# A change to a kernel

A Trainium2 kernel in raw Bass for eight cores. Each change is traced through the code before it is run; then its result is given, and at the end why.

## The inputs

From the reference program:

~~~python
D_MODEL = 2048
BATCH = 1
SEQ = 16384
DEPTH = 1
DEC_BATCH = 4
DEC_SEQ = 2048
PAST_LEN = 128
ATTN_WIDTH = D_MODEL // 2
HEAD_DIM = 64
N_HEADS = ATTN_WIDTH // HEAD_DIM
POOL_WIDTH = D_MODEL - ATTN_WIDTH
POOL_WINDOWS = (2, 4, 8, 16)
N_POOL_GROUPS = len(POOL_WINDOWS)
POOL_GROUP = POOL_WIDTH // N_POOL_GROUPS
DILATED_PATTERNS = ((128, 1), (512, 4), (2048, 16))
D_FF = 4 * D_MODEL
IN_WIDTH = 3 * ATTN_WIDTH + POOL_WIDTH
EPS = 1e-6
NEG = -1e30
kernel_name = "hybrid_dilated_attn_multiscale_pool_encoder"
def setup_inputs(seed: int = 0) -> dict:
    key = jax.random.key(seed)
    ks = jax.random.split(key, 11)
    f32 = jnp.float32
    x_prompt = jax.random.normal(ks[0], (BATCH, SEQ, D_MODEL), f32)
    x_sample = jax.random.normal(ks[1], (DEC_BATCH, DEC_SEQ, D_MODEL), f32)
    ln1_g = 1.0 + 0.02 * jax.random.normal(ks[2], (DEPTH, D_MODEL), f32)
    w_in = jax.random.normal(ks[3], (DEPTH, D_MODEL, IN_WIDTH), f32) * D_MODEL ** -0.5
    pool_w = jax.random.normal(ks[4], (DEPTH, N_POOL_GROUPS, POOL_GROUP, POOL_GROUP), f32) * POOL_GROUP ** -0.5
    pool_scale = 1.0 + 0.1 * jax.random.normal(ks[5], (DEPTH, POOL_WIDTH), f32)
    w_out = jax.random.normal(ks[6], (DEPTH, D_MODEL, D_MODEL), f32) * D_MODEL ** -0.5
    ln2_g = 1.0 + 0.02 * jax.random.normal(ks[7], (DEPTH, D_MODEL), f32)
    w1 = jax.random.normal(ks[8], (DEPTH, D_MODEL, D_FF), f32) * D_MODEL ** -0.5
    w2 = jax.random.normal(ks[9], (DEPTH, D_FF, D_MODEL), f32) * D_FF ** -0.5
    final_g = 1.0 + 0.02 * jax.random.normal(ks[10], (D_MODEL,), f32)
    return {"x_prompt": x_prompt, "x_sample": x_sample, "ln1_g": ln1_g, "w_in": w_in,
            "pool_w": pool_w, "pool_scale": pool_scale, "w_out": w_out, "ln2_g": ln2_g,
            "w1": w1, "w2": w2, "final_g": final_g}
~~~

## The kernel

This version passes the check below. Parts that the changes do not touch are left out, as marked.

~~~python
import contextlib
import numpy as np
import concourse.bass as bass
import concourse.mybir as mybir
from concourse.bass_utils import run_bass_kernel_spmd
F32 = mybir.dt.float32
BF16 = mybir.dt.bfloat16
U8 = mybir.dt.uint8
AF = mybir.ActivationFunctionType
ALU = mybir.AluOpType
D = 2048
DFF = 8192
EPS = 1e-6
NCORES = 8
KB = 1024
NREG = 7168
SEQ = [2, 3, 4, 5, 6, 7, 0, 1, 8, 9]
UNIT_ROW = (0, 1024, 4096)
HOME = {0: 0, 1: 1024, 2: 2048, 3: 5120, 4: 6144}
ROW_R2, ROW_L3 = 3072, 4096
NSTEP = 96
NSTEPS = 3 * NSTEP
LAG = 3
NPAIR = 24
KINDS = (16, 1, 4)
def step_of(i):
    u, r = divmod(i, NSTEP)
    hp, st = divmod(r, 12)
    return u, hp, st, KINDS[st % 3], st // 3
WEIGHT = {"K": 8, "Q": 8, "V": 8, "U": 8, "OP": 8, "F1": 8, "F2": 8, "MX": 2, "UH": 2, "S2": 2, "SF": 2}
def spread(dense, first, end, rest):
# ... lines 32 to 34 left out
    for ev in dense:
        out.append(ev)
        done += WEIGHT.get(ev[0], 0)
        while k < len(space) and done * (sum(space) + 1) >= due * total:
            out.append(("AT", first + k))
            k += 1
            due += space[k] if k < len(space) else 0
    assert k == len(space), (first, k)
    return out
def stage_projection():
    evs = [("X", 0, c) for c in range(4)] + [("X", 1, 0), ("X", 1, 1)]
    def keys(s, following):
        for m in range(8):
            evs.extend([("K", s, m, 0), ("K", s, m, 1)])
            if m == 3:
                evs.extend([("S", s), ("R", s)])
                if s == 9:
                    evs.append(("SH",))
            if m % 2 == 1 and following and (s or m in (3, 5)):
                evs.append(("X", s + 1, m // 2 if s else (m + 1) // 2))
    def values(s, following):
        for j in range(4):
            for n in range(2):
                evs.extend([("V", s, j, n, 0), ("V", s, j, n, 1)])
            if following:
                evs.append(("X", s + 1, j))
    def queries(u):
        for m in range(8):
            for half in range(2):
                evs.extend([("Q", u, m, half, 0), ("Q", u, m, half, 1)])
    keys(0, True)
    keys(1, False)
    queries(0)
    values(0, False)
    values(1, True)
    for s in range(2, 10):
        own_end = s < 6 and s % 2 == 1
        keys(s, s < 9 and not own_end)
        if own_end:
            queries(s // 2)
        values(s, own_end)
        if s == 8:
            evs.append(("XH",))
    evs.append(("END",))
    return evs
def stage_pooling():
    evs, pool = [("UH", m) for m in range(8)], []
    for G in range(12):
        u, g = divmod(G, 4)
        tiles = [(0, 0), (1, 0), (0, 1), (1, 1)] if u and not g else [(0, 0), (0, 1), (1, 0), (1, 1)]
        for n, (mm, half) in enumerate(tiles):
            while pool and pool[0][1] <= 2 * G + mm - 2:
                evs.append(pool.pop(0))
            for p in range(2):
                evs.append(("U", u, 2 * g + mm, half, p))
                if pool:
                    evs.append(pool.pop(0))
            mixing = ("MX", G - 2, 1, n) if n < 2 else ("MX", G - 1, 0, n - 2)
            if mixing[1] >= 0:
                while any(po[1] <= 2 * mixing[1] + 1 for po in pool):
                    evs.append(pool.pop(0))
                evs.append(mixing)
            if pool:
                evs.append(pool.pop(0))
            if half:
                pool += [("PO", 2 * G + mm, lvl) for lvl in range(g + 2)]
    return evs, pool
def stage_unit(u):
    a, last = [], None
    for m in range(16):
        for half in range(2):
            a.append(("OP", u, m, half, 0))
            if last:
                a.append(("SQ1", u) + last)
            a.append(("OP", u, m, half, 1))
            last = (m, half)
            if u == 0 and m in (2, 3):
                a.append(("MX", 11, m - 2, half))
    a.append(("SQ1", u) + last)
    fn = [("FN", u - 1, m, half) for m in range(16) for half in range(2)] if u else []
    for hf in range(2):
        for f in range(32):
            for half in range(2):
                a += [("F1", u, 32 * hf + f, half, 0), ("F1", u, 32 * hf + f, half, 1)]
                if fn and f >= 8 and not hf:
                    a.append(fn.pop(0))
            if not hf and f == 5:
                a += [("S2", u, 0), ("S2", u, 1)]
        last = None
        for m in range(16):
            for half in range(2):
                for p in range(4):
                    a.append(("F2", u, hf, m, half, p))
                    if p == 1 and hf and last:
                        a.append(("SQ2", u) + last)
                last = (m, half)
        if hf:
            a += [("SQ2", u) + last, ("SF", u, 0), ("SF", u, 1)]
    return a
PRE = 4
def program_order():
    p1 = stage_projection()
    pb, pool = stage_pooling()
    out = p1 + pb[:16] + spread(pb[16:], 0, NSTEP, 4)
    at = NSTEP
    for k in range(PRE):
        out.append(("AT", at + k))
        if k < 2:
            out.append(("MX", 10, 1, k))
        out += pool[2 * k:2 * k + 2]
    out += pool[2 * PRE:]
    at += PRE
    for u in range(3):
        d = stage_unit(u)
        end = (u + 2) * NSTEP + LAG if u < 2 else at
        if end > at:
            out += spread(d[:-50], at, end, 2) + d[-50:]
            at = end
        else:
            out += d
    return out, len(p1)
ORDER, P1_LEN = program_order()
SPLIT = {"K": 2, "Q": 2, "V": 2, "U": 2, "OP": 2, "F1": 2, "F2": 4}
ON_ACT = ("V", "S", "R", "SH", "MX", "F1", "S2", "SF")
ON_DVE = ("K", "Q", "UH", "U", "OP", "F2")
def group_of(ev):
    return ev[:-1] if ev[0] in SPLIT else ev
def count_groups():
    no, bk, before, evicted = {}, {}, {}, {}
    turn = {}
    n = {"act": 0, "dve": 0}
    for pos, ev in enumerate(ORDER):
        if ev[0] not in ON_ACT and ev[0] not in ON_DVE:
            continue
        g = group_of(ev)
        if g not in no:
            no[g] = len(no)
            bk[g] = no[g] % 8 if pos < P1_LEN else 6 + no[g] % 2
            before[g] = turn.get(bk[g])
            e = "act" if ev[0] in ON_ACT else "dve"
            n[e] += 1
            evicted[g] = (e, n[e])
            turn[bk[g]] = evicted[g]
        if pos < P1_LEN:
            end1 = (len(no), dict(n))
    return no, bk, before, evicted, end1
NO, BANK, BEFORE, EVICTED, END1 = count_groups()
def count_x():
    uses = {}
    for pos, ev in enumerate(ORDER):
        g = group_of(ev)
        if ev[0] in ("OP", "F2", "FN") and g not in uses:
            uses[g] = len(uses)
    return uses
NXB = 5
XUSE = count_x()
def count_w():
    tiles, first, last = {}, {}, {}
    for pos, ev in enumerate(ORDER):
        keys = []
        if ev[0] == "OP":
            keys = [("WO", ev[1], ev[2])]
        elif ev[0] == "F1":
            keys = [("W1", ev[1], ev[2])]
        elif ev[0] == "F2":
            keys = [("W2", ev[1], ev[2], ev[3], c) for c in range(2)]
        for k in keys:
            if k not in tiles:
                tiles[k] = len(tiles)
            last[tiles[k]] = NO[group_of(ev)] + 1
    return tiles, last
NWR = 6
WNO, WLAST = count_w()
WLIST = list(WNO)
def k_stores(s):
    return sum(2 if t in (4, 5) else 1 for t in range(s))
def v_copies(s, j):
    per = (0, 0, 1, 1, 1, 1, 2, 2, 0, 0)
    return sum(4 * per[t] for t in range(s)) + per[s] * j
def sums_of(t):
    return 8 * (t // 8) + max(t % 8, 1)
def v_stores(vt):
    return sum(1 for t in range(vt % 2, vt, 2) if t // 4 not in (6, 7))
class Engine:
    def __init__(self, e):
        self.e, self.seen = e, {}
    def wait_ge(self, s, v):
        if v > 0 and self.seen.get(s.name, 0) < v:
            self.seen[s.name] = v
            self.e.wait_ge(s, v)
def build_program():
    nc = bass.Bass("TRN2", target_bir_lowering=False)
    def din(name, shape, dt=F32):
        return nc.dram_tensor(name, list(shape), dt, kind="ExternalInput").ap()
    def dsc(name, shape, dt):
        return nc.dram_tensor(name, list(shape), dt).ap()
# ... lines 231 to 244 left out
    y = nc.dram_tensor("y", [3, 16, 2, 128, 512], F32, kind="ExternalOutput").ap()
    KT = dsc("KT", [8, 128, NREG], BF16)
    VA = dsc("VA", [NREG, 2048], BF16)
    QT = dsc("QT", [3, 8, 128, 1024], BF16)
    HB = dsc("HB", [6, 128, 8192], BF16)
    RRD = dsc("RRD", [6, 128, 512], F32)
    CAT = dsc("CAT", [3, 16, 128, 1024], BF16)
    X1D = dsc("X1D", [3, 16, 2, 128, 512], F32)
    X2D = dsc("X2D", [3, 16, 2, 128, 512], F32)
    WTB = dsc("WTB", [8, 128, 1536], BF16)
    stack = contextlib.ExitStack()
    TOP = 206 * KB + 512
    arena = stack.enter_context(nc.sbuf_tensor("arena", [128, TOP], U8))
    def view(off, shape, dt):
        n = 1
        for v in shape[1:]:
            n *= v
        nbytes = n * (4 if dt == F32 else 2)
        assert off % 4 == 0 and off + nbytes <= TOP, (off, nbytes)
        ap = arena[:, off:off + nbytes].bitcast(dt)
        if len(shape) == 3:
            ap = ap.rearrange("p (a b) -> p a b", b=shape[2])
        elif len(shape) == 4:
            ap = ap.rearrange("p (a b c) -> p a b c", b=shape[2], c=shape[3])
        return ap
    def small(name, shape, dt=F32):
        return stack.enter_context(nc.sbuf_tensor(name, shape, dt))
    def sem(name):
        return stack.enter_context(nc.semaphore(name))
    def sems(name, n):
        return [sem("%s%d" % (name, k)) for k in range(n)]
# ... lines 276 to 281 left out
    ps = stack.enter_context(nc.psum_tensor("ps", [128, 4096], F32))
    def bank(b):
        return ps[:, 512 * b:512 * b + 512]
    WQ = view(0, [128, 8, 16, 128], BF16)
# ... lines 286 to 289 left out
    WK = view(64 * KB, [128, 8, 16, 128], BF16)
# ... lines 291 to 296 left out
    WV = view(148 * KB, [128, 2, 16, 512], BF16)
# ... lines 298 to 300 left out
    WU = view(0, [128, 8, 16, 128], BF16)
    hU = [view(32 * KB + 16 * KB * k, [128, 16, 512], BF16) for k in range(3)]
    UTW = 1040
# ... lines 304 to 316 left out
    R = [view(32 * KB * k, [128, 16, 1024], BF16) for k in range(3)]
# ... lines 318 to 332 left out
    NPT = 4
# ... lines 334 to 337 left out
    def xk(m, half):
        n = 2 * m + half
        base = 32 * KB * ((2 + 2) % 3) if n < 16 else 150 * KB
        return view(base + 2 * KB * (n % 16), [128, 512], F32)
# ... lines 342 to 348 left out
    dn = sem("dn")
# ... lines 350 to 358 left out
    hu_ld, ru_ld = sems("hu_ld", 3), sems("ru_ld", 2)
    ed_ld = sem("ed_ld")
    pw_ld = sem("pw_ld")
    uh_cp, pl_d, pl_p = sem("uh_cp"), sem("pl_d"), sem("pl_p")
    mx_st = sems("mx_st", 2)
    k_ld, q_ld, wt_ld = sems("k_ld", 2), sems("q_ld", 2), sems("wt_ld", 2)
    v1_ld, v4_ld, v16_ld = sems("v1_ld", 4), sems("v4_ld", 4), sems("v16_ld", 2)
    sc_full, ex_rdy, pr_rdy, pv_done = [sem(n) for n in ("sc_full", "ex_rdy", "pr_rdy", "pv_done")]
    rc_rdy, o_rdy = sem("rc_rdy"), sem("o_rdy")
    ao_st = sem("ao_st")
    z_set = sem("z_set")
    cat_ld = sems("cat_ld", 4)
    w_ld = sems("w_ld", NWR)
    xb_ld, xb_st = sems("xb_ld", NXB), sems("xb_st", NXB)
    s2_rdy, h2_rdy = sem("s2_rdy"), sem("h2_rdy")
    as_op, r2_rdy = sem("as_op"), sem("r2_rdy")
    a_rdy = sem("a_rdy")
    xa_rdy = sem("xa_rdy")
    sf_rdy, af_op, rf_rdy = sem("sf_rdy"), sem("af_op"), sem("rf_rdy")
    y_rdy, yk_st = sem("y_rdy"), sem("yk_st")
    def evicted(q, g):
        e, n = EVICTED[g]
        q.wait_ge(ev_act if e == "act" else ev_dve, n)
    def end_of_projection(q):
        q.wait_ge(dn, END1[0])
        q.wait_ge(ev_act, END1[1]["act"])
        q.wait_ge(ev_dve, END1[1]["dve"])
    def free_h(s):
        if s in (2, 4):
            return NO["Q", s // 2, 7, 1] + 1
        return NO["V", s, 3, 1] + 1
    XST, per_slot = {}, [0] * NXB
    for g, k in XUSE.items():
        if not (g[0] == "F2" and g[1] == 2 and g[2] == 1):
            per_slot[k % NXB] += 1
        XST[k] = per_slot[k % NXB]
    XLIST, XLAST = list(XUSE), per_slot
    F2NO = {}
    for g in XUSE:
        if g[0] == "F2":
            F2NO[g] = len(F2NO)
    OPNO = {}
    for g in XUSE:
        if g[0] == "OP":
            OPNO[g] = len(OPNO)
    F1NO = {}
    for g in NO:
        if g[0] == "F1":
            F1NO[g] = len(F1NO)
    FNNO = {}
    for g in XUSE:
        if g[0] == "FN":
            FNNO[g] = len(FNNO)
    SQNO, SQFREE = {}, []
    nas = naf = 0
    for g in XUSE:
        if g[0] == "OP" and g[2] > 0:
            nas += 1
            SQNO[g] = len(SQFREE)
            SQFREE.append((0, nas))
        elif g[0] == "F2" and g[2] == 1 and g[3] > 0:
            naf += 1
            SQNO[g] = len(SQFREE)
            SQFREE.append((1, naf))
    def sq_free(q, n):
        if n >= 2:
            which, count = SQFREE[n - 2]
            q.wait_ge(af_op if which else as_op, count)
    def aT(u, f, half):
        f %= 32
        reg = R[u % 3] if f < 16 else R[(u + 1) % 3]
        return reg[:, f % 16, 512 * half:512 * half + 512]
    def acc_bank(hl, c2):
        return bank(2 + 2 * hl + c2)
    def score_ops(i):
        u, hp, st, d, part = step_of(i)
        K, Q = kt[hp % 2], qt[hp % 2]
        Q16 = Q.rearrange("p h (c i) -> p h c i", i=64)
        ops = []
        if d == 1:
            for v in (2 * part, 2 * part + 1):
                S = bank(v % 2).rearrange("p (h c i) -> p h c i", h=2, i=16)
                if v == 0:
                    ops.append((K[:, 960 + 1024:960 + 1152], Q16[:, :, :, 56:64], S[:, :, :, 0:8]))
                    ops.append((K[:, 960:960 + 128], Q16[:, :, :, 0:8], S[:, :, :, 8:16]))
                else:
                    ops.append((K[:, 960 + 128 * v:960 + 128 * v + 128], Q16[:, :, :, 8 * (v - 1):8 * (v + 1)], S))
        elif d == 4:
            c = part
            Qr = Q[:, :, (c % 2) * 512:(c % 2) * 512 + 512].rearrange("p h (r w i) -> p w h r i", w=2, i=64)[:, c // 2]
            def keys(k):
                b = 768 + 512 * k + c
                return K[:, b:b + 509:4]
            S = bank(0).rearrange("p (h r i) -> p h r i", h=2, i=64)
# ... lines 453 to 467 left out
    def value_ops(i):
        u, hp, st, d, part = step_of(i)
        P = pt[i % NPT]
# ... lines 471 to 504 left out
    def pe_program(e):
# ... lines 506 to 524 left out
        def score(i):
            u, hp, st, d, part = step_of(i)
            n = i // 12
            if i == 0:
                end_of_projection(q)
            q.wait_ge(ex_rdy, i)
            if st == 0:
                q.wait_ge(k_ld[n % 2], 16 * (n // 2 + 1))
                q.wait_ge(q_ld[n % 2], 32 * (n // 2 + 1))
            for keys, queries, out in score_ops(i):
                ins = e.matmul(out, lhsT=keys, rhs=queries, start=True, stop=True, skip_group_check=True)
            ins.then_inc(sc_full, 1)
        def open_bank(g):
            if BEFORE[g] is not None:
                eng, n = BEFORE[g]
                q.wait_ge(ev_act if eng == "act" else ev_dve, n)
            return bank(BANK[g])
        q.wait_ge(c_one, 2)
        for ev in ORDER:
# ... lines 544 to 601 left out
                                   start=(kc == 0), stop=(kc == 15))
            elif kind == "MX":
                G, dtl, half = ev[1:4]
                q.wait_ge(pw_ld, 16)
                q.wait_ge(pl_p, 2 * G + 2)
                for cc in range(2):
                    ins = e.matmul(out, lhsT=pw[:, G % 4, cc, 128 * dtl:128 * dtl + 128],
                                   rhs=pooled[(2 * G + cc) % 4][:, 512 * half:512 * half + 512],
                                   start=(cc == 0), stop=(cc == 1))
            elif kind == "OP":
                u, m, half = ev[1:4]
                t = WNO["WO", u, m]
                q.wait_ge(w_ld[t % NWR], 16 * (t // NWR + 1))
                order = list(range(8, 16)) + list(range(8))
                for k in range(8 * part, 8 * part + 8):
                    kc = order[k]
                    q.wait_ge(cat_ld[kc // 4], 16 * (u + 1))
                    ins = e.matmul(out, lhsT=wr[t % NWR][:, kc, :], rhs=R[(u + 1) % 3][:, (kc + 8) % 16, 512 * half:512 * half + 512],
                                   start=(k == 0), stop=(k == 15))
            elif kind == "F1":
                u, f, half = ev[1:4]
                t = WNO["W1", u, f]
                q.wait_ge(w_ld[t % NWR], 16 * (t // NWR + 1))
                for kc in range(8 * part, 8 * part + 8):
                    if f == 0:
                        q.wait_ge(h2_rdy, OPNO["OP", u, kc, half] + 1)
                    ins = e.matmul(out, lhsT=wr[t % NWR][:, kc, :],
                                   rhs=R[(u + 2) % 3][:, kc, 512 * half:512 * half + 512],
                                   start=(kc == 0), stop=(kc == 15))
            elif kind == "S2":
                u, half = ev[1:3]
                q.wait_ge(as_op, 30 * (u + 1))
                ins = e.matmul(out, lhsT=ones_f[:], rhs=accs[half], start=True, stop=True)
            elif kind == "F2":
                u, hf, m, half = ev[1:5]
                c = part // 2
                t = WNO["W2", u, hf, m, c]
                q.wait_ge(w_ld[t % NWR], 16 * (t // NWR + 1))
                for k in range(8 * part, 8 * part + 8):
                    if m == 0:
                        q.wait_ge(a_rdy, F1NO["F1", u, 32 * hf + k, half] + 1)
                    ins = e.matmul(out, lhsT=wr[t % NWR][:, k % 16, :], rhs=aT(u, k, half),
                                   start=(k == 0), stop=(k == 31))
            elif kind == "SF":
                u, half = ev[1:3]
                q.wait_ge(af_op, 30 * (u + 1))
                ins = e.matmul(out, lhsT=ones_f[:], rhs=accf[half], start=True, stop=True)
            if part == SPLIT.get(kind, 1) - 1:
                ins.then_inc(dn, 1)
    def act_program(e):
        q = Engine(e)
        def reciprocals(n):
            q.wait_ge(pv_done, 12 * n + 12)
            for hl in range(2):
                if n:
                    q.wait_ge(o_rdy, 2 * (n - 1) + hl + 1)
                r = rc[64 * hl:64 * hl + 64, :]
                e.activation(out=r, in_=ps[64:128, 1024 + 1024 * hl:2048 + 1024 * hl],
                             func=AF.Ln).then_inc(ln_rdy, 1)
                q.wait_ge(ln_rdy, 2 * n + hl + 1)
                e.activation(out=r, in_=r, func=AF.Exp, scale=-1.0).then_inc(rc_rdy, 1)
        q.wait_ge(c_one, 3)
        for ev in ORDER:
            kind = ev[0]
            g = group_of(ev)
            if kind in SPLIT and ev[-1] != SPLIT[kind] - 1:
                continue
            if kind == "X":
                n = 4 * ev[1] + ev[2]
                q.wait_ge(x_ld[n % 2], 16 * (n // 2 + 1))
                for k in range(2):
                    t = 2 * n + k
                    if t >= 2:
                        q.wait_ge(acc_op, sums_of(t - 2))
                    e.activation(out=sqx[k], in_=xc[n % 2][:, 2 * k:2 * k + 2, :], func=AF.Square).then_inc(sq_rdy, 1)
            elif kind == "XH":
                q.wait_ge(xh_ld, 16)
                e.activation(out=sqh, in_=xh, func=AF.Square).then_inc(sqh_rdy, 1)
            elif kind == "AT":
                i = ev[1]
                if i < NSTEPS:
                    q.wait_ge(sc_full, i + 1)
                    if i >= NPT:
                        q.wait_ge(pv_done, i - NPT + 1)
                    e.activation(out=pt[i % NPT], in_=ps[:, 0:1024], func=AF.Exp,
                                 scale=0.125).then_inc(ex_rdy, 1)
                if i >= LAG and (i - LAG) % 12 == 11:
                    reciprocals((i - LAG) // 12)
            elif kind == "S":
                q.wait_ge(dn, NO[g] + 1)
                e.activation(out=lnrow, in_=bank(BANK[g]), func=AF.Ln, scale=1.0 / D,
# ... lines 693 to 735 left out
            elif kind == "SQ1":
                u, m, half = ev[1:4]
                g = ("OP", u, m, half)
                x = xb[XUSE[g] % NXB]
                evicted(q, g)
                if m == 0:
                    q.wait_ge(c_ld[1], 16)
                    if u:
                        evicted(q, ("F2", u - 1, 1, 15, 1))
                    e.activation(out=accs[half], in_=x, func=AF.Square).then_inc(s2_rdy, 1)
                else:
# ... lines 747 to 751 left out
                e.activation(out=R[(u + 2) % 3][:, m, 512 * half:512 * half + 512], in_=x, func=AF.Copy,
                             scale=g2[:, m:m + 1]).then_inc(h2_rdy, 1)
                e.dma_start(out=X1D[u, m, half], in_=x).then_inc(xb_st[XUSE[g] % NXB], 16)
            elif kind == "SQ2":
                u, m, half = ev[1:4]
                g = ("F2", u, 1, m, half)
                x = xk(m, half) if u == 2 else xb[XUSE[g] % NXB]
                q.wait_ge(xa_rdy, F2NO[g] + 1)
                if m == 0:
                    q.wait_ge(y_rdy, 32 * u)
                    e.activation(out=accf[half], in_=x, func=AF.Square).then_inc(sf_rdy, 1)
                else:
                    n = SQNO[g]
                    sq_free(q, n)
                    e.activation(out=sq[n % 2], in_=x, func=AF.Square).then_inc(sf_rdy, 1)
                if u < 2:
                    e.dma_start(out=X2D[u, m, half], in_=x).then_inc(xb_st[XUSE[g] % NXB], 16)
            elif kind == "F1":
                n = F1NO[g]
# ... lines 771 to 776 left out
                e.activation(out=rl[n % 2], in_=bank(BANK[g]), func=AF.Relu).then_inc(ev_act, 1)
            elif kind in ("S2", "SF"):
                u, half = ev[1:3]
                buf = accs[half] if kind == "S2" else accf[half]
# ... lines 781 to 788 left out
    def dve_program(e):
        q = Engine(e)
        adds = 0
        def normalise(n):
            if n:
                q.wait_ge(ao_st, 16 * n)
            for hl in range(2):
                q.wait_ge(rc_rdy, 2 * n + hl + 1)
                o = aost[64 * hl:64 * hl + 64, :].rearrange("p (i c b) -> p i c b", c=8, b=2)
                acc_hl = ps[0:64, 1024 + 1024 * hl:2048 + 1024 * hl]
                r = rc[64 * hl:64 * hl + 64, :]
                e.tensor_tensor(out=o, in0=acc_hl.rearrange("p (b c i) -> p i c b", b=2, i=64),
                                in1=r.rearrange("p (b c i) -> p i c b", b=2, i=64), op=ALU.mult).then_inc(o_rdy, 1)
        q.wait_ge(c_ld[0], 16)
        for ev in ORDER:
# ... lines 804 to 909 left out
            elif kind == "PO":
# ... lines 911 to 925 left out
                else:
                    q.wait_ge(ed_ld, 16)
                    mean = sa[:, 8 - w // 2:1032 - w // 2]
                    for k, cols in enumerate((mean[:, 0:8], mean[:, 1016:1024])):
                        e.tensor_tensor(out=cols, in0=cols, in1=edge[:, G, 8 * k:8 * k + 8], op=ALU.mult).then_inc(pl_d, 1)
                        adds += 1
                    q.wait_ge(pl_d, adds)
                    if n >= 4:
                        q.wait_ge(dn, NO["MX", (n - 4) // 2, 1, 1] + 1)
                    e.scalar_tensor_tensor(out=pooled[n % 4], in0=mean, scalar=1.0 / w, in1=t[:, 8:1032],
                                           op0=ALU.mult, op1=ALU.subtract).then_inc(pl_p, 1)
            elif kind == "AT":
                i = ev[1]
                if i < NSTEPS:
                    u, hp, st, d, part = step_of(i)
                    n = i // 12
                    q.wait_ge(wt_ld[n % 2], 16 * (n // 2 + 1))
                    q.wait_ge(ex_rdy, i + 1)
                    p = pt[i % NPT].rearrange("p (a b c) -> p a b c", a=2, c=512 if d < 16 else 256)
                    if d == 16:
                        w = wt[n % 2][:, 1024:1536].rearrange("p (a c) -> p a c", a=2).unsqueeze(2)
                        w = w.to_broadcast([128, 2, 2, 256])
                    else:
                        lo = 0 if d == 1 else 512
                        w = wt[n % 2][:, lo:lo + 512].unsqueeze(1).to_broadcast([128, 2, 512])
                        p = p[:, :, 0, :]
                    e.tensor_tensor(out=p, in0=p, in1=w, op=ALU.mult).then_inc(pr_rdy, 1)
                if i >= LAG and (i - LAG) % 12 == 11:
                    normalise((i - LAG) // 12)
            elif kind == "OP":
                k = XUSE[g]
                q.wait_ge(dn, NO[g] + 1)
                q.wait_ge(xb_ld[k % NXB], 16 * (k // NXB + 1))
                e.tensor_tensor(out=xb[k % NXB], in0=bank(BANK[g]), in1=xb[k % NXB], op=ALU.add).then_inc(ev_dve, 1)
            elif kind == "F2":
                u, hf, m, half = ev[1:5]
                n = F2NO[g]
                q.wait_ge(dn, NO[g] + 1)
                q.wait_ge(r2_rdy, 2 * u + half + 1)
                if n >= 2:
                    q.wait_ge(xa_rdy, n - 1)
                e.tensor_tensor(out=tt[n % 2], in0=bank(BANK[g]), in1=accs[half], op=ALU.mult).then_inc(ev_dve, 1)
            elif kind == "FN":
                u, m, half = ev[1:4]
                k = XUSE[g]
                q.wait_ge(c_ld[2], 16)
                q.wait_ge(rf_rdy, 2 * u + half + 1)
                q.wait_ge(xb_ld[k % NXB], 16 * (k // NXB + 1))
                e.scalar_tensor_tensor(out=xb[k % NXB], in0=xb[k % NXB], scalar=gf[:, m:m + 1], in1=accf[half],
                                       op0=ALU.mult, op1=ALU.mult).then_inc(y_rdy, 1)
        q.wait_ge(xa_rdy, len(F2NO))
        q.wait_ge(sf_rdy, 96)
        for m in range(16):
            for half in range(2):
                q.wait_ge(rf_rdy, 5 + half)
                x = xk(m, half)
                e.scalar_tensor_tensor(out=x, in0=x, scalar=gf[:, m:m + 1], in1=accf[half],
                                       op0=ALU.mult, op1=ALU.mult).then_inc(y_rdy, 1)
    def pool_program(e):
        q = Engine(e)
        tiles = 0
        def weight_tile(t):
            if t >= NWR:
                q.wait_ge(dn, WLAST[t - NWR])
            key = WLIST[t]
            if key[0] == "WO":
                src = wo_d[key[2]]
            elif key[0] == "W1":
                src = w1_d[key[2]]
            else:
                src = w2_d[key[2], key[3], key[4]]
            e.dma_start(out=wr[t % NWR], in_=src.rearrange("p (a b) -> p a b", b=128)).then_inc(w_ld[t % NWR], 16)
        def add_keys(n):
            s, k = n // 4 + 4, n % 4
            q.wait_ge(kd_rdy, n + 1)
            q.wait_ge(kd_st[0], 16 * 4)
            q.wait_ge(kd_st[1], 16 * 4)
            r = ROW_L3 + 512 * (s - 6)
            e.dma_start(out=KT[2 * k:2 * k + 2, :, r:r + 512].rearrange("m p r -> p m r"), in_=kdup[n % 2],
                        accum_op=ALU.add).then_inc(ka_st[n % 2], 16)
        def add_values(vt):
            s, j = vt // 4, vt % 4
            n = v_copies(s, j) + 1
            q.wait_ge(vd_rdy, n + 1)
            q.wait_ge(vd_st[0], 16 * 4)
            q.wait_ge(vd_st[1], 16 * 4)
            r = ROW_L3 + 512 * (s - 6) + 128 * j
            e.dma_start(out=VA[r:r + 128, :], in_=vdup[n % 2], accum_op=ALU.add).then_inc(va_st, 16)
        e.memset(ones_f[:], 1.0).then_inc(c_one, 1)
        e.memset(ones_b[:], 1.0).then_inc(c_one, 1)
        e.memset(epsc[:], EPS).then_inc(c_one, 1)
        for m in range(8):
            if m == 2:
                q.wait_ge(h_rdy, 3)
            e.dma_start(out=WK[:, m], in_=wk_d[m].rearrange("p (a b) -> p a b", b=128)).then_inc(wk_ld[m], 16)
        for ev in ORDER:
            kind = ev[0]
            g = group_of(ev)
            whole = kind not in SPLIT or ev[-1] == SPLIT[kind] - 1
# ... lines 1025 to 1034 left out
            elif kind == "K" and ev[3] == 0:
                s, m = ev[1:3]
                if s == 2 and m == 0:
                    e.dma_start(out=WTB, in_=wtab_d).then_inc(c_wtb, 16)
                if s in (6, 7) and m >= 5:
                    add_keys(4 * (s - 4) + m - 5)
                if s in (7, 8) and m == 1:
                    add_values(4 * s - 1)
            elif kind == "V" and ev[3:] == (0, 0):
                s, j = ev[1:3]
                vt = 4 * s + j
                if s in (6, 7) and j == 0:
                    add_keys(4 * (s - 4) + 3)
                if s in (6, 7) and j:
                    add_values(vt - 1)
                if s in (6, 7):
                    m = 4 * (s - 6) + j
                    q.wait_ge(dn, NO["Q", 2, 7, 1] + 1)
                    e.dma_start(out=WU[:, m], in_=wu_d[m].rearrange("p (a b) -> p a b", b=128)).then_inc(wu_ld, 16)
            elif kind == "XH":
                q.wait_ge(sqh_rdy, 1)
                for k, w in enumerate((8, 4, 2, 1)):
                    q.wait_ge(acch_op, k)
                    o = acch.unsqueeze(1) if w == 1 else sqh[:, 0:w, :]
                    e.tensor_tensor(out=o, in0=sqh[:, 0:w, :], in1=sqh[:, w:2 * w, :], op=ALU.add).then_inc(acch_op, 1)
                q.wait_ge(acc_op, 80)
                e.dma_start(out=pw, in_=pw_d.rearrange("p (a b c) -> p a b c", b=2, c=256)).then_inc(pw_ld, 16)
            elif kind == "END":
                end_of_projection(q)
                for k in range(2):
                    e.memset(qt[k], 0.0).then_inc(z_set, 1)
            elif kind == "UH" and ev[1] == 7:
                evicted(q, g)
                for t in range(NWR):
                    weight_tile(t)
                tiles = NWR
            elif kind == "SQ1" and ev[2] > 0:
                u, m, half = ev[1:4]
                g = ("OP", u, m, half)
                n = 30 * u + 2 * (m - 1) + half
                q.wait_ge(s2_rdy, OPNO[g] + 1)
                q.wait_ge(as_op, n - 1)
                e.tensor_tensor(out=accs[half], in0=accs[half], in1=sq[SQNO[g] % 2], op=ALU.add).then_inc(as_op, 1)
            elif kind == "SQ2" and ev[2] > 0:
                u, m, half = ev[1:4]
                n = 30 * u + 2 * (m - 1) + half
                q.wait_ge(sf_rdy, 32 * u + 2 * m + half + 1)
                q.wait_ge(af_op, n - 1)
                e.tensor_tensor(out=accf[half], in0=accf[half], in1=sq[SQNO["F2", u, 1, m, half] % 2],
                                op=ALU.add).then_inc(af_op, 1)
            elif kind == "F1" and whole:
                u, f, half = ev[1:4]
                n = F1NO[g]
                evicted(q, g)
                if f == 0 and half == 0:
                    q.wait_ge(dn, NO["U", 2, 7, 1] + 1)
                if f % 32 == 0 and (u or f):
                    before = ("F2", u, 0, 15, 1) if f else ("F2", u - 1, 1, 15, 1)
                    q.wait_ge(dn, NO[before] + 1)
                if f % 32 == 16:
                    q.wait_ge(dn, NO["OP", u, 15, 1] + 1)
                e.tensor_tensor(out=aT(u, f, half), in0=rl[n % 2], in1=rl[n % 2], op=ALU.mult).then_inc(a_rdy, 1)
            elif kind == "F2" and whole:
                u, hf, m, half = ev[1:5]
                k, n = XUSE[g], F2NO[g]
                evicted(q, g)
                q.wait_ge(xb_ld[k % NXB], 16 * (k // NXB + 1))
                o = xb[k % NXB]
                if u == 2 and hf == 1:
                    o = xk(m, half)
                    q.wait_ge(pv_done, NSTEPS)
                    q.wait_ge(ao_st, 16 * 24)
                    q.wait_ge(dn, NO["F1", 2, 63, 1] + 1)
                e.tensor_tensor(out=o, in0=xb[k % NXB], in1=tt[n % 2], op=ALU.add).then_inc(xa_rdy, 1)
            while whole and g in NO and tiles >= NWR and tiles < len(WLIST) and WLAST[tiles - NWR] <= NO[g] + 1:
                weight_tile(tiles)
                tiles += 1
    def sp_program(e):
        q = Engine(e)
        def x_chunk(n):
            if n >= 2:
                q.wait_ge(h_rdy, n - 1)
                q.wait_ge(sq_rdy, 2 * (n - 1))
            if n == 4:
                q.wait_ge(wk_ld[4], 16)
            c = n % 4
            e.dma_start(out=xc[n % 2], in_=xt_d[n // 4][:, 4 * c:4 * c + 4, :]).then_inc(x_ld[n % 2], 16)
        def store_keys(s):
            evicted(q, ("K", s, 7))
            rows = [HOME[SEQ[s] // 2] + 512 * (s % 2)]
            if s in (4, 5):
                rows.append(ROW_R2 + 512 * (s % 2))
            for r in rows:
                e.dma_start(out=KT[:, :, r:r + 512].rearrange("m p r -> p m r"), in_=kst[s]).then_inc(k_st, 16)
        def store_masked_keys(n):
            k, r = n % 4, ROW_L3 + 512 * (n // 4)
            q.wait_ge(kd_rdy, n + 1)
            e.dma_start(out=KT[2 * k:2 * k + 2, :, r:r + 512].rearrange("m p r -> p m r"),
                        in_=kdup[n % 2]).then_inc(kd_st[n % 2], 16)
# ... lines 1134 to 1146 left out
        def store_queries(n):
            q.wait_ge(ev_dve, EVICTED["Q", n // 8, n % 8, 1][1])
            e.dma_start(out=QT[n // 8, n % 8], in_=qst[n % 4]).then_inc(q_st[n % 4], 16)
        def load_h(t):
            if t >= 3:
                q.wait_ge(dn, NO["U", (t - 3) // 2, 7, (t - 3) % 2] + 1)
            q.wait_ge(hb_st[t % 2], 16 * 3)
            e.dma_start(out=hU[t % 3], in_=HB[t].rearrange("p (a b) -> p a b", b=512)).then_inc(hu_ld[t % 3], 16)
        def load_rows(u):
            if u == 2:
                evicted(q, ("U", 0, 7, 1))
            q.wait_ge(rr_st[0], 16 * 3)
            q.wait_ge(rr_st[1], 16 * 3)
            e.dma_start(out=rrU[u % 2], in_=RRD[2 * u:2 * u + 2].rearrange("a p t -> p a t")).then_inc(ru_ld[u % 2], 16)
        def store_mixed(mo):
            evicted(q, ("MX", mo // 2, mo % 2, 1))
            e.dma_start(out=CAT[mo // 8, 8 + mo % 8], in_=mxs[mo % 2]).then_inc(mx_st[mo % 2], 16)
        def load_pair(n):
            u, hp = divmod(n, 8)
            R0 = UNIT_ROW[u]
            if n >= 2:
                q.wait_ge(sc_full, 12 * (n - 1))
                q.wait_ge(pr_rdy, 12 * (n - 1))
            e.dma_start(out=kt[n % 2], in_=KT[hp, :, R0:R0 + 3072]).then_inc(k_ld[n % 2], 16)
            q.wait_ge(z_set, 2)
            for hl in range(2):
                r = slice(64 * hl, 64 * hl + 64)
                e.dma_start(out=qt[n % 2][r, hl, :], in_=QT[u, hp, r, :]).then_inc(q_ld[n % 2], 16)
            e.dma_start(out=wt[n % 2], in_=WTB[hp]).then_inc(wt_ld[n % 2], 16)
        def load_v1(n, part):
            u, hp = divmod(n, 8)
            if n:
                q.wait_ge(pv_done, 12 * (n - 1) + 3 * part + 2)
            b = UNIT_ROW[u] + 960 + 256 * part
            vc = slice(256 * hp, 256 * hp + 256)
            e.dma_start(out=v1[:, 2 * part:2 * part + 2, :],
                        in_=VA[b:b + 256, vc].rearrange("(v p) c -> p v c", p=128)).then_inc(v1_ld[part], 16)
            if part == 0:
                e.dma_start(out=v1[:, 8, :], in_=VA[b + 1024:b + 1152, vc]).then_inc(v1_ld[0], 16)
        def load_v4(n, part):
            u, hp = divmod(n, 8)
            if n:
                q.wait_ge(pv_done, 12 * (n - 1) + 3 * part + 3)
            b = UNIT_ROW[u] + 768
            vc = slice(256 * hp, 256 * hp + 256)
            e.dma_start(out=v4[:, part], in_=VA[b:b + 1536, vc].rearrange("(k p r) c -> r p k c", p=128, r=4)[part]
                        ).then_inc(v4_ld[part], 16)
# ... lines 1194 to 1207 left out
        def store_heads(n):
            q.wait_ge(o_rdy, 2 * n + 2)
            e.dma_start(out=CAT[n // 8, n % 8], in_=aost).then_inc(ao_st, 16)
# ... lines 1211 to 1226 left out
        def load_x(k):
            if k >= len(XLIST):
                return
            g = XLIST[k]
            if k >= NXB:
                b = XLIST[k - NXB]
                if b[0] == "F2" and b[1] == 2 and b[2] == 1:
                    q.wait_ge(xa_rdy, F2NO[b] + 1)
                else:
                    q.wait_ge(xb_st[k % NXB], 16 * XST[k - NXB])
                if b[0] == "OP":
                    q.wait_ge(h2_rdy, OPNO[b] + 1)
                elif b[0] == "F2" and b[2] == 1 and b[1] < 2:
                    q.wait_ge(sf_rdy, 32 * b[1] + 2 * b[3] + b[4] + 1)
            if g[0] == "OP":
                u, m, half = g[1:4]
                src = xt_d[2 * u + half][:, m, :]
            elif g[0] == "F2":
                u, hf, m, half = g[1:5]
                w = ("F2", u, 0, m, half) if hf else ("OP", u, m, half)
                q.wait_ge(xb_st[XUSE[w] % NXB], 16 * XST[XUSE[w]])
                src = X1D[u, m, half]
            else:
                u, m, half = g[1:4]
                w = ("F2", u, 1, m, half)
                q.wait_ge(xb_st[XUSE[w] % NXB], 16 * XST[XUSE[w]])
                src = X2D[u, m, half]
            e.dma_start(out=xb[k % NXB], in_=src).then_inc(xb_ld[k % NXB], 16)
        def store_x(k):
            g = XLIST[k]
            if g[0] == "OP" or g[0] == "F2" and g[2] == 1:
                return
            elif g[0] == "F2":
                q.wait_ge(xa_rdy, F2NO[g] + 1)
                dst = X1D[g[1], g[3], g[4]]
            else:
                q.wait_ge(y_rdy, FNNO[g] + 1)
                dst = y[g[1], g[2], g[3]]
            e.dma_start(out=dst, in_=xb[k % NXB]).then_inc(xb_st[k % NXB], 16)
# ... lines 1266 to 1274 left out
        for ev in ORDER:
# ... lines 1276 to 1381 left out
            elif kind == "AT":
                i = ev[1]
                n, st = divmod(i - LAG, 12)
                if n >= 0:
                    if st >= 1:
                        p, k = divmod(st - 1, 3)
                        if k == 0 and p < 2:
                            load_v16(n, p + 2)
                        if n + 1 < NPAIR:
                            if k == 0 and p >= 2:
                                load_v16(n + 1, p - 2)
                            elif k == 1:
                                load_v1(n + 1, p)
                            elif k == 2:
                                load_v4(n + 1, p)
                    elif n and n < NPAIR:
                        load_v4(n, 3)
                    if st == 0 and n and n + 1 < NPAIR:
                        load_pair(n + 1)
                    if st == 2 and heads < n:
                        store_heads(heads)
                        heads += 1
                if i == NSTEP - 12:
                    load_cat(0, 2)
                    load_cat(0, 3)
                if i == NSTEP + 2:
                    load_cat(0, 0)
                if i == NSTEP + LAG:
                    while heads < 8:
                        store_heads(heads)
                        heads += 1
                    load_cat(0, 1)
            elif kind == "F2" and ev[5] == 0 and ev[2] == 1 and ev[1] < 2 and ev[4] == 0:
                u, m = ev[1], ev[3]
                if m == 1:
                    for quarter in (2, 3, 0):
                        load_cat(u + 1, quarter)
                elif m == 13:
                    while heads < 8 * u + 16:
                        store_heads(heads)
                        heads += 1
                    load_cat(u + 1, 1)
            if g in XUSE and (kind not in SPLIT or ev[-1] == SPLIT[kind] - 1):
                k = XUSE[g]
                if k >= 1:
                    store_x(k - 1)
                load_x(k + 3)
        for m in range(16):
            for half in range(2):
                q.wait_ge(y_rdy, 64 + 2 * m + half + 1)
                e.dma_start(out=y[2, m, half], in_=xk(m, half)).then_inc(yk_st, 16)
        q.wait_ge(yk_st, 16 * 32)
        for k in range(NXB):
            q.wait_ge(xb_st[k], 16 * XLAST[k])
    with nc.Block() as block:
        @block.tensor
        def _(e):
            pe_program(e)
        @block.scalar
        def _(e):
            act_program(e)
        @block.vector
        def _(e):
            dve_program(e)
        @block.gpsimd
        def _(e):
            pool_program(e)
        @block.sync
        def _(e):
            sp_program(e)
    stack.close()
    return nc
def _wtab():
    sl = np.array([2.0 ** (-8.0 * (h + 1) / 16) for h in range(16)], dtype=np.float64)
    i = np.arange(128)[:, None].astype(np.float64)
    w = np.zeros((8, 128, 1536), dtype=np.float32)
    for h in range(16):
        hl, out = h % 2, w[h // 2]
        for d, n, col in ((1, 16, 0), (4, 4, 512)):
            wide = 256 // n
            for c in range(n):
                cls = 2 * (c % 8) + c // 8 if n == 16 else c
                j = (n * np.arange(wide // 2) + cls)[None, :].astype(np.float64)
                o = col + 256 * hl + wide * c
                out[:, o:o + wide // 2] = np.exp(-sl[h] * d * np.abs(j - i - 64)) * (j >= i)
                out[:, o + wide // 2:o + wide] = np.exp(-sl[h] * d * np.abs(j - i + 64)) * (j <= i)
        j = np.arange(64)[None, :].astype(np.float64)
        for two in range(2):
            o = 1024 + 128 * two + 64 * hl
            out[:, o:o + 64] = np.exp(-sl[h] * 16 * np.abs(j - i + 64)) * (j <= i)
            o = 1280 + 128 * hl + 64 * two
            k = i // 2
            out[:, o:o + 64] = np.exp(-sl[h] * 16 * np.abs(k + 64 - j)) * (i % 2 == two) * (j >= k)
    return w
def _edge(pos, T):
    out = np.zeros((4, len(pos)), dtype=np.float32)
    for g, w in enumerate((2, 4, 8, 16)):
        out[g] = w / (np.clip(pos + w // 2, 0, T) - np.clip(pos - w // 2, 0, T)).astype(np.float32)
    return out
def _rows(x, lo, hi):
    T = x.shape[0]
    out, ok = np.zeros((hi - lo, D), dtype=np.float32), np.zeros(hi - lo, dtype=np.float32)
    a, b = max(lo, 0), min(hi, T)
    if b > a:
        out[a - lo:b - lo] = x[a:b]
        ok[a - lo:b - lo] = 1.0
    return out, ok
_NC_CACHE = {}
def kernel(x_prompt, x_sample, ln1_g, w_in, pool_w, pool_scale, w_out, ln2_g, w1, w2, final_g):
# ... lines 1491 to 1496 left out
    def by_columns(w):
        n = w.shape[1] // 128
        return f(w.reshape(16, 128, n, 128).transpose(2, 1, 0, 3).reshape(n, 128, 2048))
    def channels(v, n):
        return f(f(v).reshape(n, 128).T)
# ... lines 1502 to 1514 left out
    for c in range(NCORES):
# ... lines 1516 to 1524 left out
        vx = np.zeros((128, 40), dtype=np.float32)
        for s, b in enumerate(SEQ):
            x, lo = spans[b // 2]
            rows, ok = _rows(x, lo + 512 * (b % 2), lo + 512 * (b % 2) + 512)
# ... lines 1529 to 1540 left out
        in_maps.append(dict(common, xt=xt, xh=xh, vx=vx, mab=mab, edge=edge))
# ... lines 1542 to 1555 left out
~~~

## The check

Each version is built for the chip and then run in the instruction-level simulator with its race detector on. The run must end, and the outputs must be finite and agree with the reference within bounds. A version can fail by a data race, a semaphore race, a deadlock, NaN or inf, wrong values, a read of memory that it has not written, or a refusal by the build. The simulator fills memory that was never written with NaN and refuses most reads of bytes that still belong to an earlier tile. The race detector takes semaphore waits and drains, with what follows from them, as order. Queue order serves between TensorE's matmuls and transposes, except in the row-tile case below; on another engine it does not order a compute instruction's write after an earlier compute instruction's read, whatever the distance. It also counts as data races, when nothing orders them, two engines on one PSUM bank and 32-partition quadrant, reads included; two matmuls from different row tiles of one tiling mode into one bank and quadrant; and two Pool instructions in which different Q7 cores both read or both write the same 16 partitions, the cores being counted from each operand's start partition. A wait on an engine's compute instruction covers its earlier compute instructions. Most reads of SBUF or PSUM bytes last written under another tensor's name are refused, padding included.

## Change 1, to the kernel above

~~~diff
--- before.py
+++ after.py
@@ -99,6 +99,7 @@
             if half:
                 pool += [("PO", 2 * G + mm, lvl) for lvl in range(g + 2)]
     return evs, pool
+LATE = [(14, 0), (15, 0), (14, 1), (15, 1)]
 def stage_unit(u):
     a, last = [], None
     for m in range(16):
@@ -108,6 +109,8 @@
                 a.append(("SQ1", u) + last)
             a.append(("OP", u, m, half, 1))
             last = (m, half)
+            if u and m == 0:
+                a.append(("SF", u - 1, half))
             if u == 0 and m in (2, 3):
                 a.append(("MX", 11, m - 2, half))
     a.append(("SQ1", u) + last)
@@ -121,15 +124,23 @@
             if not hf and f == 5:
                 a += [("S2", u, 0), ("S2", u, 1)]
         last = None
-        for m in range(16):
-            for half in range(2):
-                for p in range(4):
-                    a.append(("F2", u, hf, m, half, p))
-                    if p == 1 and hf and last:
-                        a.append(("SQ2", u) + last)
-                last = (m, half)
+        tiles = [(m, half) for m in range(16) for half in range(2)]
+        if u == 2 and hf:
+            tiles[28:] = LATE
+        for m, half in tiles:
+            for p in range(4):
+                a.append(("F2", u, hf, m, half, p))
+                if p == 1 and hf and last:
+                    a.append(("SQ2", u) + last)
+            if u == 2 and hf and (m, half) == LATE[2]:
+                a.append(("SF", 2, 0))
+                a += [("FY", m, 0) for m in range(5)]
+            last = (m, half)
         if hf:
-            a += [("SQ2", u) + last, ("SF", u, 0), ("SF", u, 1)]
+            a.append(("SQ2", u) + last)
+    if u == 2:
+        a += [("FY", m, 0) for m in range(5, 16)]
+        a += [("SF", 2, 1)] + [("FY", m, 1) for m in range(16)]
     return a
 PRE = 4
 def program_order():
@@ -401,6 +412,11 @@
     for g in XUSE:
         if g[0] == "OP":
             OPNO[g] = len(OPNO)
+    LASTPOS = {}
+    for u in range(3):
+        tiles = [g[3:5] for g in XUSE if g[0] == "F2" and g[1:3] == (u, 1)]
+        for k, t in enumerate(tiles):
+            LASTPOS[(u,) + t] = k
     F1NO = {}
     for g in NO:
         if g[0] == "F1":
@@ -644,7 +660,7 @@
                                    start=(k == 0), stop=(k == 31))
             elif kind == "SF":
                 u, half = ev[1:3]
-                q.wait_ge(af_op, 30 * (u + 1))
+                q.wait_ge(af_op, 75 if (u, half) == (2, 0) else 30 * (u + 1))
                 ins = e.matmul(out, lhsT=ones_f[:], rhs=accf[half], start=True, stop=True)
             if part == SPLIT.get(kind, 1) - 1:
                 ins.then_inc(dn, 1)
@@ -973,10 +989,10 @@
                 q.wait_ge(xb_ld[k % NXB], 16 * (k // NXB + 1))
                 e.scalar_tensor_tensor(out=xb[k % NXB], in0=xb[k % NXB], scalar=gf[:, m:m + 1], in1=accf[half],
                                        op0=ALU.mult, op1=ALU.mult).then_inc(y_rdy, 1)
-        q.wait_ge(xa_rdy, len(F2NO))
-        q.wait_ge(sf_rdy, 96)
-        for m in range(16):
-            for half in range(2):
+            elif kind == "FY":
+                m, half = ev[1:3]
+                q.wait_ge(xa_rdy, F2NO["F2", 2, 1, m, half] + 1)
+                q.wait_ge(sf_rdy, 64 + LASTPOS[2, m, half] + 1)
                 q.wait_ge(rf_rdy, 5 + half)
                 x = xk(m, half)
                 e.scalar_tensor_tensor(out=x, in0=x, scalar=gf[:, m:m + 1], in1=accf[half],
@@ -1077,9 +1093,9 @@
                 e.tensor_tensor(out=accs[half], in0=accs[half], in1=sq[SQNO[g] % 2], op=ALU.add).then_inc(as_op, 1)
             elif kind == "SQ2" and ev[2] > 0:
                 u, m, half = ev[1:4]
-                n = 30 * u + 2 * (m - 1) + half
-                q.wait_ge(sf_rdy, 32 * u + 2 * m + half + 1)
-                q.wait_ge(af_op, n - 1)
+                n = 30 * u + LASTPOS[u, m, half] - 2
+                q.wait_ge(sf_rdy, 32 * u + LASTPOS[u, m, half] + 1)
+                q.wait_ge(af_op, n if u == 2 and (m, half) in LATE else n - 1)
                 e.tensor_tensor(out=accf[half], in0=accf[half], in1=sq[SQNO["F2", u, 1, m, half] % 2],
                                 op=ALU.add).then_inc(af_op, 1)
             elif kind == "F1" and whole:
@@ -1426,9 +1442,9 @@
                 if k >= 1:
                     store_x(k - 1)
                 load_x(k + 3)
-        for m in range(16):
-            for half in range(2):
-                q.wait_ge(y_rdy, 64 + 2 * m + half + 1)
+        for half in range(2):
+            for m in range(16):
+                q.wait_ge(y_rdy, 64 + 16 * half + m + 1)
                 e.dma_start(out=y[2, m, half], in_=xk(m, half)).then_inc(yk_st, 16)
         q.wait_ge(yk_st, 16 * 32)
         for k in range(NXB):
~~~

### Trace

**Step 1, the hunks.**
- `LATE` is a list of four tiles. `stage_unit` puts `("SF", u - 1, half)` after `OP` (u, 0, half) for u ≥ 1. This touches PSUM banks 6/7, `accf`, `dn` and `rf_rdy`.
- The unit 2, second-half `F2` tile order becomes (14,0), (15,0), (14,1), (15,1) at its end. `SF` (2,0) and five `FY` events follow tile (14,1), and the other `FY` events and `SF` (2,1) come last.
- `LASTPOS` maps a tile to its position in the unit's second `F2` pass.
- The PE wait for `SF` (2,0) becomes `af_op` ≥ 75.
- The DVE tail becomes `FY` events on `xk`, with waits on `xa_rdy`, `sf_rdy` and `rf_rdy`.
- The pool `SQ2` add takes its counts from `LASTPOS`, with a stricter wait for `LATE` tiles.
- The SP tail stores y for all of half 0, then all of half 1.

**Step 2, does the moved SF of units 0 and 1 still meet its data and bank?** PE order is now OP(u,0,0), SF(u-1,0), OP(u,0,1), SF(u-1,1). `BANK` and `BEFORE` are computed from `ORDER`, so `open_bank` follows the new turns.

For u = 1 the wait is `30 * (u + 1)` with the event's own unit 0, so 30, which is every add of that unit. The pool makes those adds at SQ2 events that precede OP(1,0,0), with no dependence on it. ACT reaches the SF after the last SQ2 of the old unit, and SQ1(1,0,0) after SF(0,0). No cycle appears.

The consumer is `FN`, at f ≥ 8 of F1, far later. The next overwrite of `accf` is SQ2 with m = 0, which waits `y_rdy` ≥ 32·u, so all FN events have read it. The body of ACT's SF is partly left out, so nothing is claimed of its unprinted waits.

**Step 3, spread and pool weight prefetch.** For u < 2, `d[-50:]` stays dense, and two SF events fewer stand in that tail. SF is "whole" in the pool program and may trigger `weight_tile`, whose wait is at most `NO[g] + 1`. The pool has already issued the SQ2 adds that SF depends on, so PE can reach that count.

**Step 4, the reordered tiles.** `tiles[28:]` replaces exactly four entries: positions 0 to 27 are m = 0..13, then 28 = (14,0), 29 = (15,0), 30 = (14,1), 31 = (15,1). The m inside `for m in range(5)` belongs to the comprehension, so `last = (m, half)` remains (14,1).

W2 tiles for m = 14 and 15 number four, which fit in six slots together, and no later tile claims those slots. `XUSE`, `F2NO` and `SQNO` all derive from `ORDER`, so they follow the new sequence.

SQ2 of a tile falls in part 1 of the next: SQ2(14,0) during (15,0), SQ2(15,0) during (14,1), SQ2(14,1) during (15,1). ACT and pool see the same order.

**Step 5, the pool adds.** `n = 30 * u + LASTPOS[u, m, half] - 2`.
- First trip in unit 2, (1,0): position 2, n = 60, wait `af_op` ≥ 59.
- Middle, (7,1): position 15, n = 73, wait 72. Alternating halves make the add two back the one on the same buffer, and it is covered.
- (14,0): position 28, n = 86, wait 86.
- (15,0): position 29, n = 87, wait 87. This covers (14,0), the previous add on `accf[0]`.
- (15,1): position 31, n = 89, wait 89, covering (14,1).

The add chain itself is ordered. For units 0 and 1, `LASTPOS` equals 2m + half, so the old counts come back.

**Step 6, is 75 enough for SF(2,0)?** The matmul reads `rhs=accf[half]` with half 0 after `q.wait_ge(af_op, 75 ...)`. The semaphore counts one per add over both halves: `SQFREE.append((1, naf))` numbers them so, and the pool's own n is the number of earlier adds.

Units 0 and 1 give 60. In unit 2, positions 2 to 27 give 26 more, reaching 86; (14,0) makes 87 and (15,0) makes 88. The half-0 accumulation is therefore complete at 88.

Count 75 is reached after position 16, tile (8,0). It would be 60 + 15 only if the fifteen half-0 adds came first, and they alternate with half 1. The adds for half 0 of m = 9..15 are not covered by this wait.

**Step 7, does something else order them?** PE before SF(2,0) also waits through `open_bank`. Groups alternate between two banks, so the previous user of SF's bank is F2(15,0), two groups back. Its DVE eviction waited `xa_rdy` ≥ n - 1, where n is F2NO of (15,0). This covers the pool's final add for tile (13,1) and, by the engine rule, earlier pool instructions.

In the pool's order, SQ2(13,0) stands before the F2(13,1) add, since it falls in part 1 of that tile. So half-0 adds up to m = 13 are ordered after all, which narrows step 6.

SQ2(14,0) is issued after the F2(14,0) add, in part 1 of (15,0). SQ2(15,0) is in part 1 of (14,1). Neither lies behind that wait.

Matmul waits of (15,0) and (14,1) are on `w_ld`, whose loads were issued earlier, when slots freed. `a_rdy` is awaited only at m = 0. Opening the bank for (14,1) uses the eviction of (14,0), which is older still.

Thus the pool's writes to `accf[0]` for (14,0) and (15,0) and PE's read have no chain between them. The page on the architecture in the Trainium skill says engines run in parallel and synchronise only through semaphores. Queue position in `ORDER` gives no cross-engine order.

**Step 8, consequences and timing.** PE spends a whole tile on (14,1) before SF, so the adds may well have landed in practice, leaving the numbers right. The detector works from order, not luck, so it flags the pair regardless.

**Step 9, deadlock around FY.** DVE does evict(14,1), FY(0..4, 0), evict(15,1). FY waits `rf_rdy` ≥ 5, from ACT's SF(2,0), which follows SQ2(15,0) on ACT. PE's SF(2,0) needs only evict(15,0), so there is no cycle.

FY waits `xa_rdy` for its tile and `sf_rdy` ≥ 64 + position + 1, so the squares have read x. The operands match the old tail.

**Step 10, stores.** FN gives `y_rdy` 64. FY order is half 0 with m = 0..15, then half 1. The wait `64 + 16 * half + m + 1` gives 65 for the first, 80 for (15,0) and 96 for (15,1). It matches.

**Step 11, weighing.** One fault remains: the threshold 75 where 88 is needed, leaving the last two half-0 adds unordered against the PE read of `accf[0]`. It holds on every schedule as missing order, while wrong values are only possible. The forecast is a data race reported in SBUF on `accf[0]` between the pool adds and the `SF` (2,0) matmul.

Verdict before the run: it fails with a data race (chance of passing: 4 in 100).

### Result

The version failed with a data race.

~~~text
RaceCondition: Single-core race (core 0)
READ(arena) without proper synchronization with prior op WRITE(arena) which is Pool instruction #1245, but this READ is only synchronized with Pool instructions through #1242.
Prior Instruction I-34359 :  PL TensorTensor out=[dt.float32@arena_set+37376:[[52864, 128], [1, 512]]] in=[dt.float32@arena_set+37376:[[52864, 128], [1, 512]], dt.float32@arena_set+34304:[[52864, 128], [1, 512]]] op=AluOpType.add  update:S[af_op]++1
Current Instruction I-24646 :  PE Matmult out=[dt.float32@ps_set+3072:[[4096, 128], [1, 512]]] in=[dt.float32@arena_set+37376:[[52864, 128], [1, 512]], dt.float32@ones_f_set:[[128, 128], [1, 128]]] start_tensor_calc=True stop_tensor_calc=True tile_size=(128, 128) tile_position=(0, 0)  update:S[dn]++1
~~~

## Trying a fix

Steps 6 and 7 found this. The Pool add #1245 on `accf[0]` is that of tile (14,0), unordered before the `SF` (2,0) matmul into bank 6; the bank wait reaches only #1242, the `F2` add of (13,1). The wait must be 88, covering (15,0) too.

~~~diff
--- before.py
+++ after.py
@@ -661,5 +661,5 @@
             elif kind == "SF":
                 u, half = ev[1:3]
-                q.wait_ge(af_op, 75 if (u, half) == (2, 0) else 30 * (u + 1))
+                q.wait_ge(af_op, 88 if (u, half) == (2, 0) else 30 * (u + 1))
                 ins = e.matmul(out, lhsT=ones_f[:], rhs=accf[half], start=True, stop=True)
             if part == SPLIT.get(kind, 1) - 1:
~~~

Count 88 is the add of (15,0), the last one on `accf[0]`, so the matmul reads finished sums. That add stands before `SF` (2,0) in `ORDER` and needs nothing behind it, so no cycle forms. Adds 89 and 90 wait for 88 and 89, so their increments are ordered after the counted ones. The remaining risk is a second fault in the `FY` tail or in the unprinted ACT lines, and it looks small. Chance of passing: 94 in 100.

The patched version passed the check.

The run confirms that count 88 orders the `SF` (2,0) matmul and that no further fault shows in the simulator; the patched version was not run on a chip. The patch cures the fault and adds no surplus order, because 88 is the add of (15,0), the last one on `accf[0]`. It gives up no part of the change: `SF` (2,0) still waits for neither of the last two half-1 adds. `SF` (2,1) keeps 90 and needs no mending.

## Why change 1 failed

The deciding rule comes from the check's text and the Trainium skill's architecture page: engines are ordered by semaphores and what follows from them, not by position in `ORDER`. Before the change, `30 * (u + 1)` made both `SF` matmuls of unit 2 wait for 90, every add of both halves. On a chip no other order stands here either, so stale sums are possible.

The trace in hindsight. Steps 6 and 7 decided it: the count of 88 against 75, then the `xa_rdy` cover that ends at the `F2` add of (13,1).

One phrase is false. Step 9: "PE's SF(2,0) needs only evict(15,0)"; it also waits for `af_op` ≥ 75, and for 88 in the patched version. The adds of (8,0) and (15,0) supply those counts, and both stand before `SF` (2,0) in the Pool's order, so the absence of a cycle stands.

Steps 2 and 9 lean on ACT's partly left-out `SF` body; step 2 says so, while step 9 takes the `rf_rdy` increment there without saying it. The patched version keeps the moved `SF` events, the `FY` waits and the y stores, so its pass agrees with the no-deadlock and store counts of steps 2, 9 and 10. The trace named no second fault, and the run showed none.

To carry over. When a reduction is moved ahead of the last adds of the other half and its wait becomes a literal count, recount the shared semaphore in the producer's actual order, both halves included, up to the last add on the buffer read. Then check whether any other wait reaches that add.
